# A change to a kernel

A Trainium2 kernel in raw Bass. Each change is traced through the code before it is run; then its result is given, and at the end why.

## The inputs

From the reference program:

~~~python
D_MODEL = 1024
BATCH = 1
SEQ = 128
DEPTH = 2
DEC_BATCH = 1
DEC_SEQ = 512
PAST_LEN = 128
GRID_W = 64
N_HEADS = 8
N_KV = 2
HEAD_DIM = 64
GQA = N_HEADS // N_KV
WINDOW = 128
BLOCK = 128
ATT_SCALE = HEAD_DIM ** -0.5
ROPE_BASE = 10000.0
ROPE_PAIRS = HEAD_DIM // 4
DN_HEADS = 4
DK = 128
DV = 128
DN_CONV = 5
CHUNK = 64
N_DIR = 2
ATT_Q = N_HEADS * HEAD_DIM
ATT_KV = N_KV * HEAD_DIM
DN_QK = DN_HEADS * DK
DN_V = DN_HEADS * DV
DN_CONV_CH = 2 * DN_QK + DN_V
MIX_WIDTH = ATT_Q + DN_V
IN_DIM = ATT_Q + 2 * ATT_KV + DN_CONV_CH + DN_V + 2 * N_DIR * DN_HEADS
SPLIT_POINTS = (ATT_Q, ATT_Q + ATT_KV, ATT_Q + 2 * ATT_KV, ATT_Q + 2 * ATT_KV + DN_CONV_CH,
                ATT_Q + 2 * ATT_KV + DN_CONV_CH + DN_V,
                ATT_Q + 2 * ATT_KV + DN_CONV_CH + DN_V + N_DIR * DN_HEADS)
N_EXPERTS = 16
N_GROUPS = 4
EXPERTS_PER_GROUP = N_EXPERTS // N_GROUPS
TOP_K = 2
D_FF = 512
EPS = 1e-6
kernel_name = "hybrid_swa_gdn_grouped_moe_diffusion_step"
~~~

The reference program's inputs, by name, type and shape:

~~~text
x_prompt: float32 [1, 128, 1024]
x_sample: float32 [1, 512, 1024]
cache_k: float32 [1, 2, 128, 2, 64]
cache_v: float32 [1, 2, 128, 2, 64]
state_dn: float32 [1, 2, 2, 4, 128, 128]
c: float32 [1, 1024]
c_ctx: float32 [1024]
w_ada: float32 [2, 1024, 6144]
b_ada: float32 [2, 6144]
norm_attn: float32 [2, 1024]
norm_ffn: float32 [2, 1024]
w_in: float32 [2, 1024, 2832]
conv_w: float32 [2, 5, 1536]
a_log: float32 [2, 2, 4]
dt_bias: float32 [2, 2, 4]
q_norm: float32 [2, 64]
k_norm: float32 [2, 64]
sink: float32 [2, 8]
o_norm: float32 [2, 128]
w_out: float32 [2, 1024, 1024]
router_w: float32 [1024, 16]
router_bias: float32 [16]
w_gate: float32 [2, 16, 1024, 512]
w_up: float32 [2, 16, 1024, 512]
w_down: float32 [2, 16, 512, 1024]
~~~

## The kernel

This version passes the check below. Parts that the changes do not touch are left out, as marked.

~~~python
from contextlib import ExitStack
import concourse.bass as bass
from concourse import mybir
import math
import numpy as np
ALU = mybir.AluOpType
ACT = mybir.ActivationFunctionType
AX = mybir.AxisListType
F32 = mybir.dt.float32
I32 = mybir.dt.int32
F32R = mybir.dt.float32r
P = 128
D = 1024
KD = D // P
# ... lines 15 to 19 left out
NH, NKV, HD = 8, 2, 64
GQA = NH // NKV
NDIR, DH, DK = 2, 4, 128
# ... lines 23 to 25 left out
ATT_Q, ATT_KV = NH * HD, NKV * HD
# ... lines 27 to 32 left out
FF = 512
KF = FF // P
# ... lines 35 to 40 left out
PIECES, PIECE = 6, 2048
# ... lines 42 to 78 left out
    at, cols, out = 0, {}, []
# ... lines 80 to 93 left out
class Phase:
# ... lines 95 to 98 left out
    def sem(self, name):
        s = self.ctx.enter_context(self.nc.semaphore(f"{self.name}_{name}_{self.l}"))
        self.sems.append(s)
        return s
# ... lines 103 to 114 left out
        self.eng, self.sem, self.n = eng, sem, 0
# ... lines 116 to 119 left out
def col(ap, n=P):
# ... lines 121 to 128 left out
        self.G, self.A, self.bank = G, A, bank
# ... lines 130 to 168 left out
def setup_phase(nc, A, G):
    with ExitStack() as ctx:
        ph = Phase(nc, ctx, "setup")
# ... lines 172 to 174 left out
        first = FirstRows(ph, G, A, 2)
# ... lines 176 to 224 left out
                dve.tensor_copy(G.beforeb[:, :], G.c("before"))
# ... lines 226 to 235 left out
def x_stats(ph, G, l, act, junk, ready):
    sq, lns = ph.sem("x_sq_done"), ph.sem("x_ln_done")
# ... lines 238 to 246 left out
class Adaln:
    def __init__(self, ph, G, A, l, which, hi_of, lo_of, rows, junk):
        self.ph, self.G, self.A, self.l, self.which, self.hi_of, self.lo_of = ph, G, A, l, which, hi_of, lo_of
# ... lines 250 to 252 left out
        self.scaled, self.h_ready = ph.sem("h_scaled"), ph.sem("h_ready")
        self.turned, self.act_took, self.dve_took = ph.sem("h_turned"), ph.sem("act_took"), ph.sem("dve_took")
    def act_take(self, act, t):
        for half in range(2):
            act.wait_ge(self.turned, 2 * t + half + 1)
            act.activation(self.hi_of(t, half), self.turned_half(t, half), ACT.Copy).then_inc(self.act_took, 1)
    def turned_half(self, t, half):
        return self.G.ps[:, 2 * (t % 2) + half, :].rearrange("p (k n) -> p k n", k=4)
    def dve_rows(self, dve, t):
        G, c, b = self.G, int(t > 0), t % self.nrow
        if t == 0:
            dve.wait_ge(G.mod_in, 32 * (self.l + 1))
        if t >= self.nrow:
            dve.wait_ge(self.turned, 2 * (t - self.nrow) + 2)
# ... lines 267 to 270 left out
    def dve_take(self, dve, t):
        for half in range(2):
            dve.wait_ge(self.act_took, 2 * t + half + 1)
            dve.tensor_tensor(self.lo_of(t, half), self.turned_half(t, half), self.hi_of(t, half).bitcast(F32),
                              ALU.subtract).then_inc(self.dve_took, 1)
    def pe_tile(self, pe, t):
# ... lines 277 to 279 left out
        for half in range(2):
            for k in range(4):
                at = (4 * half + k) * P
                tr = pe.transpose(self.G.ps[:, 2 * (t % 2) + half, k * P:(k + 1) * P],
                                  self.rows[:, t % self.nrow, at:at + P], self.G.c("ident"))
            tr.then_inc(self.turned, 1)
class Joined:
    def __init__(self, ph, G, A, l, R, place):
        self.G, self.A, self.l, self.R, self.place = G, A, l, R, place
        self.got = [ph.dma_sem(G.soft[f"y_got{t}"]) for t in range(NT)]
        self.first, self.both, self.gated, self.added = (ph.sem(n) for n in ("y_first", "y_both", "y_gated", "x_added"))
        self.sq, self.lns, self.rstd_ready = (ph.sem(n) for n in ("x_sq_done", "x_ln_done", "x_rstd_ready"))
# ... lines 292 to 299 left out
    def act_first(self, act, t):
        a = self.place(t, 0)
        act.wait_ge(self.got[t], 32)
        act.activation(a, a, ACT.Copy, scale=self.R.gates[:, 0, t:t + 1]).then_inc(self.first, 1)
# ... lines 304 to 311 left out
    def dve_sum(self, dve, t):
        G, a, b = self.G, self.place(t, 0), self.place(t, 1)
        if t == 0:
            dve.wait_ge(G.gate_in, 16 * self.l)
        dve.wait_ge(self.first, t + 1)
# ... lines 317 to 322 left out
def projection_phase(nc, l, A, G, M, before):
    QKH = NH + NKV
    NQK = 2 * DH
    with ExitStack() as ctx:
        ph = Phase(nc, ctx, "projection", l)
# ... lines 328 to 337 left out
        RS, RC = 2, 2
        at = [0]
# ... lines 340 to 349 left out
        xa, lo, hi, nb, lnb = (ph.sb(n, [P, NT, NDIR * DH]) for n in ("xa", "lo", "hi", "nb", "lnb"))
# ... lines 351 to 375 left out
        loaded = [ph.sem(f"in_loaded{i}") for i in range(RS)]
# ... lines 377 to 379 left out
        s_ = {n: ph.sem(n) for n in names}
# ... lines 381 to 384 left out
        def take_turn(op, eng, n, sem, **kw):
            eng.wait_ge(s_["turn_p"], n + 1)
            bank = G.ps[:, 4 + n % 4, :]
# ... lines 388 to 391 left out
            ins.then_inc(s_[sem], 1)
# ... lines 393 to 411 left out
        def low_block(dve, n):
            dve.wait_ge(s_["w_hi"], n + 1)
            dve.tensor_tensor(raw_block(n, ring_r), raw_block(n), high_block(n).bitcast(F32), ALU.subtract).then_inc(s_["w_lo"], 1)
        with nc.Block() as block:
# ... lines 416 to 450 left out
            def _(pe):
                def rows(g, tiles, between=None):
                    r0 = {QG: 0, KVG: NT, ZG: 2 * NT}[g]
                    for t in tiles:
                        r = r0 + t
                        if t == 0:
                            pe.wait_ge(s_["w_lo"], {QG: QB, KVG: CB0, ZG: len(blocks)}[g])
# ... lines 458 to 460 left out
                        for k in range(KD):
                            if k == KD // 2 and between is not None:
                                ada.pe_tile(pe, between)
                            hi, lo = h_hi[:, k, t * P:(t + 1) * P], h_low(k, t, t + 1)[:, 0, :]
                            w_hi, w_lo = high_of(g)[:, k, 0:n], ring_r[:, g % RS, k, 0:n]
# ... lines 466 to 469 left out
                def q_turn(n):
# ... lines 471 to 475 left out
                    bank = G.ps[:, 4 + n % 4, :]
                    if n < NT:
                        for k in range(GQA):
                            tr = pe.transpose(bank[:, k * P:(k + 1) * P], G.qkv[:, n, 2 * k * HD:2 * (k + 1) * HD], G.c("ident"))
                    else:
                        u = n - NT
                        tr = pe.transpose(bank[:, 0:P], kctx[:, :] if u == NT else G.qkv[:, u, ATT_Q:ATT_Q + ATT_KV], G.c("ident"))
                    tr.then_inc(s_["turn_p"], 1)
# ... lines 484 to 491 left out
                for ct in range(CT):
                    g = C0G + ct // 4
                    pe.wait_ge(s_["w_lo"], CB0 + ct + 1)
                    if ct >= 2:
                        pe.wait_ge(s_["chan_taken"], 2 * (ct - 1))
                    w_hi, w_lo = high_block(CB0 + ct), raw_block(CB0 + ct, ring_r)
# ... lines 498 to 527 left out
                for which, sem, taken in ((2, "vt_p", "v_taken"), (1, "kt_p", "k_taken")):
                    for t in range(NT):
# ... lines 530 to 533 left out
                        for h in range(DH):
                            tr = pe.transpose(G.ps[:, 2 * (which - 1) + t % 2, h * P:(h + 1) * P],
                                              G.qkvT[:, which * DH + h, tok0(t):tok0(t) + P], G.c("ident"))
                        tr.then_inc(s_[sem], 1)
            @block.scalar
            def _(act):
                def take_row(r):
# ... lines 541 to 549 left out
                    act.activation(dst, src, ACT.Copy).then_inc(s_["row_taken"], 1)
# ... lines 551 to 565 left out
                def high(n):
# ... lines 567 to 572 left out
                    act.activation(high_block(n), raw_block(n), ACT.Copy).then_inc(s_["w_hi"], 1)
# ... lines 574 to 611 left out
                for ct in range(CT):
# ... lines 613 to 617 left out
                    act.activation(raw[:, ct % RC, 2 + LAT:2 + LAT + P], G.ps[:, b, P:2 * P], ACT.Copy).then_inc(s_["chan_taken"], 1)
# ... lines 619 to 621 left out
                    act.activation(cvs[:, ct % RC, :], raw[:, ct % RC, 0:OUTL], ACT.Copy, scale=cwT[:, ct:ct + 1]).then_inc(s_["tap0"], 1)
# ... lines 623 to 636 left out
                act.activation(lo[:, :, :], lo[:, :, :], ACT.Exp).then_inc(s_["e1"], 1)
# ... lines 638 to 640 left out
                act.activation(lo[:, :, :], lo[:, :, :], ACT.Ln, bias=1.0).then_inc(s_["l1"], 1)
# ... lines 642 to 653 left out
                for t in range(NT):
                    act.wait_ge(s_["vt_p"], t + 1)
                    act.activation(M.vrow[:, t, :], G.ps[:, 2 + t % 2, :], ACT.Copy).then_inc(s_["v_taken"], 1)
            @block.vector
            def _(dve):
# ... lines 659 to 756 left out
                dve.tensor_tensor(lo[:, :, :], lo[:, :, :], hi[:, :, :], ALU.subtract).then_inc(s_["x_ready"], 1)
# ... lines 758 to 776 left out
                dve.tensor_tensor(M.dec[:, :, :, :], M.gtot[:, :, :, :], M.cum[:, :, :, :], ALU.subtract).then_inc(s_["gc_read"], 1)
# ... lines 778 to 786 left out
class Units:
    STRIP, N = 32, 128
    NU = 6 * D // 512
    def __init__(self, ph, G, A, l):
        self.G, self.A, self.l = G, A, l
# ... lines 792 to 795 left out
        at = (KD - NT) * 512
# ... lines 797 to 800 left out
        self.cleared, self.small_in, self.loaded, self.done, self.ready = (
            ph.sem(n) for n in ("ada_cleared", "ada_small_in", "ada_in", "ada_done", "mod_ready"))
        self.out = [ph.sem(f"mod_out{i}") for i in range(2)]
        self.out_in = ph.sem("out_weights_in")
    def bank(self, j=None):
# ... lines 806 to 827 left out
    def all_transfers(self, sp):
        for i in range(len(self.todo)):
            if i:
                sp.wait_ge(self.done, i)
# ... lines 832 to 841 left out
    def load_out_weights(self, sp):
        w = self.A.w_out[self.l]
        sp.wait_ge(self.done, len(self.todo))
        for k in range(ATT_Q // P):
            for h in range(2):
                for kv in range(NKV):
                    first = (kv * GQA + k) * HD
                    sp.dma_start(self.out_weights(k, h)[kv * HD:(kv + 1) * HD, :],
                                 w[first:first + HD, h * 512:(h + 1) * 512]).then_inc(self.out_in, 16)
# ... lines 851 to 853 left out
    def products(self, pe, n):
# ... lines 855 to 864 left out
        at, rows = l * self.NU + u, DEPTH * self.NU
# ... lines 866 to 868 left out
        mm.then_inc(self.done, 1)
    def take(self, dve, n):
        i = self.of_pair(n)
        if i is None:
            return
        if i >= 2:
            dve.wait_ge(self.out[i % 2], 32 * (i // 2))
        dve.wait_ge(self.done, i + 1)
        if self.todo[i] in self.scales:
            dve.scalar_tensor_tensor(out=self.rows[:, i % 2, :], in0=self.bank(), scalar=1.0, in1=self.gains[:, self.scales.index(self.todo[i]), :],
                                     op0=ALU.add, op1=ALU.mult).then_inc(self.ready, 1)
        else:
            dve.tensor_copy(self.rows[:, i % 2, :], self.bank()).then_inc(self.ready, 1)
def mixer_phase(nc, l, A, G, M):
# ... lines 883 to 886 left out
    with ExitStack() as ctx:
        ph = Phase(nc, ctx, "mixer", l)
# ... lines 889 to 908 left out
        s_ = {n: ph.sem(n) for n in names}
# ... lines 910 to 927 left out
        bank = lambda b: G.ps[:, b, :].rearrange("p (h n) -> p h n", h=DH)
        blocks = lambda b, c=0: G.ps[:, b, 256 * c:256 * (c + 1)].rearrange("p (h n) -> p h n", h=DH)
        with nc.Block() as block:
# ... lines 931 to 944 left out
            def _(pool):
# ... lines 946 to 950 left out
                for s in range(NT):
# ... lines 952 to 962 left out
                    for d in range(2):
# ... lines 964 to 969 left out
                        pool.tensor_tensor(Sg[:, d], S[:, st, d], col(M.gtot[:, d, tt[d], :]), ALU.mult).then_inc(s_["sg_done"], 1)
# ... lines 971 to 977 left out
            def _(pe):
# ... lines 979 to 997 left out
                def turn(n):
                    t, j, run = pair(n)
                    pe.wait_ge(s_["norm_done"], n + 1)
                    if n:
                        pe.wait_ge(s_["out_done"], n)
                    for kv in range(NKV):
                        for i in range(len(run)):
                            tr = pe.transpose(G.ps[:, 6 + kv, i * P:(i + 1) * P], pr[:, kv, i * P:(i + 1) * P], G.c("ident"))
                    tr.then_inc(s_["pt_p"], 1)
# ... lines 1007 to 1023 left out
                def four(b, lhsT, rhs, sem):
                    for h in range(DH):
                        mm = pe.matmul(G.ps[:, b, h * P:(h + 1) * P], lhsT(h), rhs(h), start=True, stop=True)
                    mm.then_inc(s_[sem], 1)
                def eight(b, c, lhsT, rhs, sem):
# ... lines 1029 to 1032 left out
                    mm.then_inc(s_[sem], 1)
                for s in range(NT):
# ... lines 1035 to 1057 left out
                    for v in range(LV):
# ... lines 1059 to 1069 left out
                        for d in range(2):
                            pe.wait_ge(s_["t1_done"], lev(s, v, d))
                            if v:
                                pe.wait_ge(s_["y_done"], lev(s, v - 1, d, LV - 1))
# ... lines 1074 to 1117 left out
            def _(act):
# ... lines 1119 to 1126 left out
                def take(n):
                    nk = len(pair(n)[2]) * P
                    act.wait_ge(s_["pt_p"], n + 1)
                    act.activation(pT[:, :, 0:nk], G.ps[:, 6:8, 0:nk], ACT.Copy).then_inc(s_["pt_taken"], 1)
# ... lines 1131 to 1133 left out
                for s in range(NT):
# ... lines 1135 to 1143 left out
                    for d in range(2):
                        act.wait_ge(s_["x0_p"], at(s, d))
                        act.activation(flat(X[:, d]), G.ps[:, d, 0:256], ACT.Copy).then_inc(s_["x0_done"], 1)
                    for v in range(LV):
                        for d in range(2):
                            act.wait_ge(s_["t1_p"], lev(s, v, d))
                            act.activation(flat(T1[:, d]), G.ps[:, d, 0:256], ACT.Copy).then_inc(s_["t1_done"], 1)
# ... lines 1151 to 1156 left out
                    act.activation(flat(T1L[:, :, :]), G.ps[:, 2, 0:256], ACT.Copy, scale=-1.0).then_inc(s_["t1l_done"], 1)
# ... lines 1158 to 1165 left out
                    for d in range(2):
                        act.wait_ge(s_["u2_done"], at(s, d))
                        act.activation(flat(w[:, d]), G.ps[:, d, :], ACT.Copy).then_inc(s_["w_done"], 1)
# ... lines 1169 to 1172 left out
            def _(dve):
# ... lines 1174 to 1200 left out
                for s in range(NT):
                    tt, st, n0 = tiles(s), 0 if s == 0 else 1, s * PER
                    sc = lambda a, d: col(a[:, d, tt[d], :])
                    for d in range(2):
                        dve.wait_ge(s_["g_p"], at(s, d))
# ... lines 1206 to 1214 left out
                    for d in range(2):
                        dve.wait_ge(s_["kq_p"], at(s, d))
                        dve.tensor_tensor(QK[:, d], bank(2 + d), E[:, d], ALU.mult).then_inc(s_["qk_done"], 1)
                    stats(n0)
                    for v in range(LV):
                        for d in range(2):
# ... lines 1221 to 1225 left out
                            dve.tensor_tensor(X[:, d], X[:, d], blocks(d, 1), ALU.subtract).then_inc(s_["x_done"], 1)
                            dve.wait_ge(s_["yy_p"], lev(s, v, d))
                            if v:
                                dve.wait_ge(s_["y_done"], lev(s, v - 1, d, LV - 1))
                            else:
                                dve.wait_ge(s_["y0_done"], at(s, d))
                            if v < LV - 1:
                                dve.tensor_tensor(Y[:, d], Y[:, d], blocks(2 + d), ALU.subtract).then_inc(s_["y_done"], 1)
# ... lines 1234 to 1249 left out
                    for d in range(2):
                        dve.wait_ge(s_["ks_p"], at(s, d))
                        ch.link(dve.tensor_tensor(z[:, d], bank(d), sc(M.ecum, d), ALU.mult))
                        dve.tensor_tensor(z[:, d], M.vrow[:, tt[d], :].rearrange("p (h n) -> p h n", h=DH), z[:, d],
                                          ALU.subtract).then_inc(s_["z_done"], 1)
                    stats(n0 + 2)
                    for d in range(2):
                        dve.wait_ge(s_["xz_p"], at(s, d))
                        dve.tensor_tensor(u2[:, d], bank(d), sc(M.dec, d), ALU.mult).then_inc(s_["u2_done"], 1)
                    norm(n0 + 2)
                    for d in range(2):
                        dve.wait_ge(s_["ds_p"], at(s, d))
                        dve.wait_ge(s_["sg_done"], at(s, d))
                        dve.tensor_tensor(S[:, st, d], Sg[:, d], bank(2 + d), ALU.add).then_inc(s_["st_done"], 1)
# ... lines 1264 to 1275 left out
def tail_phase(nc, l, A, G, M, R):
    with ExitStack() as ctx:
        ph = Phase(nc, ctx, "tail", l)
        KA = ATT_Q // P
        NR = 2 * NT
        BM, BL, BO, NOB, BX = 0, 1, 2, 3, 6
        wo, gate, tmp, gain = (G.carve(a, s) for a, s in ((KA * D, (KD - KA, D)), (KD * D, (2, D)), ((KD + 2) * D, (2, 512)), ((KD + 3) * D, (DK,))))
# ... lines 1283 to 1286 left out
        def pool_of(buffer):
            flat, at = buffer, [0]
            def take(*shape):
                at[0] += math.prod(shape)
                view = flat[:, at[0] - math.prod(shape):at[0]]
                if len(shape) == 1:
                    return view
                names = "abcd"[:len(shape)]
                return view.rearrange(f"p ({' '.join(names)}) -> p {' '.join(names)}", **dict(zip(names, shape)))
# ... lines 1296 to 1322 left out
        names = ("wd_in gain_in gate_in mrow_in row2_in rt_in raw_in h_out0 h_out1 h_out2 chain sq_done ss_done ln_done rs_done z_done mix_ready turned "
                 "m_took out_p mul_done x_done xt_p x_took x_sq ms_done lnx rstd_done scaled h_ready mrow_p mcol_done rwc_done "
                 "brow_p brow_done logit_p lg_done sig_done sel_ready cnt_p pos_p nch_done base_p hot_done idx_p idx_ready").split()
        s_ = {n: ph.sem(n) for n in names}
        with nc.Block() as block:
            @block.sync
            def _(sp):
# ... lines 1330 to 1340 left out
                sp.dma_start(gate, A.mod_rows[l][:, 2 * D:3 * D].partition_broadcast(P)).then_inc(s_["gate_in"], 16)
# ... lines 1342 to 1345 left out
                for j in range(2, PIECES):
# ... lines 1347 to 1351 left out
                sp.wait_ge(s_["raw_in"], 16 * PIECES)
            @block.gpsimd
            def _(pool):
                pool.wait_ge(s_["turned"], NT)
# ... lines 1356 to 1358 left out
                pool.indirect_dma_start(out=R.xg, out_offset=None, in_=A.h_table,
                                        in_offset=bass.IndirectOffsetOnAxis(ap=R.idx[:, 0:1], axis=0)).then_inc(G.soft["gathered"], 16)
            @block.tensor
            def _(pe):
                def part(r, first):
                    t, h = r // 2, r % 2
                    for k in range(KA) if first else range(KA, KD):
                        src = M.aT[:, k, :] if first else mT[:, k - KA, :]
                        w = M.out_weights(k, h) if first else wo[:, k - KA, h * 512:(h + 1) * 512]
# ... lines 1368 to 1370 left out
                def turn(t):
                    pe.wait_ge(s_["mix_ready"], t + 1)
                    if t:
                        pe.wait_ge(s_["m_took"], t)
                    for k in range(DH):
                        tr = pe.transpose(G.ps[:, BM, k * P:(k + 1) * P], M.o[:, t, k * P:(k + 1) * P], G.c("ident"))
                    tr.then_inc(s_["turned"], 1)
                def x_turn(r):
# ... lines 1379 to 1382 left out
                    for k in range(4):
                        at = (4 * h + k) * P
                        tr = pe.transpose(G.ps[:, BX + r % 2, k * P:(k + 1) * P], G.x[:, t, at:at + P], G.c("ident"))
                    tr.then_inc(s_["xt_p"], 1)
# ... lines 1387 to 1398 left out
                turn(0)
# ... lines 1400 to 1407 left out
                for r in range(NR):
# ... lines 1409 to 1414 left out
                    if r % 2 == 0 and r // 2 + 1 < NT:
                        turn(r // 2 + 1)
# ... lines 1417 to 1445 left out
            def _(act):
                def take_m(t):
                    act.wait_ge(s_["turned"], t + 1)
                    act.activation(mT[:, :, t * P:(t + 1) * P], G.ps[:, BM, :].rearrange("p (k n) -> p k n", k=DH),
                                   ACT.Copy).then_inc(s_["m_took"], 1)
                def take_x(r):
                    t, h = r // 2, r % 2
                    act.wait_ge(s_["xt_p"], r + 1)
                    act.activation(hT[h][:, :, t * P:(t + 1) * P], G.ps[:, BX + r % 2, :].rearrange("p (k n) -> p k n", k=4),
                                   ACT.Copy).then_inc(s_["x_took"], 1)
# ... lines 1456 to 1466 left out
                for r in range(NR):
# ... lines 1468 to 1482 left out
                    elif t:
                        store(t - 1)
                act.activation(warm[:, 1:2], G.eps[:, :], ACT.Sigmoid)
                last = (NT - 1) % 3
                act.wait_ge(s_["scaled"], NT)
                act.wait_ge(s_["rstd_done"], NT)
                act.activation(rows[:, last, :], rows[:, last, :], ACT.Copy, scale=rstd[:, NT - 1:NT]).then_inc(s_["scaled"], 1)
# ... lines 1490 to 1495 left out
            def _(dve):
                ch = Chain(dve, s_["chain"])
                def gated(t):
                    o = M.o[:, t, :].rearrange("p (h n) -> p h n", h=DH)
                    ch.link(dve.tensor_tensor(o, o, col(rs[:, t, :]), ALU.mult))
                    ch.link(dve.tensor_tensor(o, o, row(gain, DH), ALU.mult))
                    dve.tensor_tensor(M.o[:, t, :], M.o[:, t, :], G.z[:, t, :], ALU.mult).then_inc(s_["mix_ready"], 1)
                def add(r):
                    t, h = r // 2, r % 2
                    dve.wait_ge(s_["out_p"], r + 1)
                    dve.tensor_tensor(tmp[:, r % 2, :], G.ps[:, BO + r % NOB, :], gate[:, int(t > 0), h * 512:(h + 1) * 512],
# ... lines 1507 to 1539 left out
                for c in range(2):
                    ins = dve.tensor_tensor(rwc[:, c], rw[:, :, :], col(mcol[:, (2 + c) * KD:(3 + c) * KD], NE), ALU.mult)
# ... lines 1542 to 1551 left out
                for r in range(NR):
# ... lines 1553 to 1556 left out
                    elif t + 2 < NT:
# ... lines 1558 to 1562 left out
                last = NT - 1
                dve.wait_ge(s_[f"h_out{last % 3}"], 16)
                dve.tensor_tensor(rows[:, last % 3, :], G.x[:, last, :], scale[:, 1, :], ALU.mult).then_inc(s_["scaled"], 1)
                dve.wait_ge(s_["xt_p"], NR)
                dve.tensor_copy(hT[1][:, :, last * P:T], G.ps[:, BX + 1, :].rearrange("p (k n) -> p k n", k=4)).then_inc(s_["x_took"], 1)
                dve.wait_ge(s_["logit_p"], NT - 1)
                dve.wait_ge(s_["rstd_done"], NT - 1)
                ch.link(dve.tensor_tensor(lg[:, 0:last, :], G.ps[:, BL, 0:last * NE].rearrange("p (t e) -> p t e", e=NE),
                                          col(rstd[:, 0:last], NE), ALU.mult))
                dve.tensor_tensor(lg[:, 0:last, :], lg[:, 0:last, :], brow[:, 0:last, :], ALU.add).then_inc(s_["lg_done"], 1)
                dve.wait_ge(s_["logit_p"], NT)
                dve.wait_ge(s_["rstd_done"], NT)
                dve.scalar_tensor_tensor(out=lg[:, last, :], in0=G.ps[:, BM, 0:NE], scalar=rstd[:, last:NT], in1=brow[:, last, :],
# ... lines 1576 to 1584 left out
                dve.tensor_tensor(by4(sel), rank[:, :, :], col(gsel[:, :, :].rearrange("p t g -> p (t g)"), EPG),
                                  ALU.mult).then_inc(s_["sel_ready"], 1)
                dve.wait_ge(s_["scaled"], NT + 1)
                dve.tensor_tensor(rows[:, last % 3, :], rows[:, last % 3, :], shift[:, 1, :], ALU.add).then_inc(s_["h_ready"], 1)
# ... lines 1589 to 1599 left out
                ch.link(dve.tensor_tensor(sAB[:, 0, :], sum2[:, :], sAB[:, 1, :], ALU.subtract))
                ch.link(dve.tensor_tensor(ge[:, :, :], col(pairs(sAB), MAXC + 1), row(G.c("bounds"), 2 * NT), ALU.is_ge))
                dve.tensor_reduce(cidx[:, :], ge[:, :, 1:], AX.X, ALU.add)
                ch.link(dve.tensor_tensor(onec[:, :, :], ge[:, :, 0:MAXC], ge[:, :, 1:], ALU.subtract))
                ch.link(dve.scalar_tensor_tensor(out=pp[:, :], in0=cidx[:, :], scalar=-float(P), in1=pairs(sAB), op0=ALU.mult, op1=ALU.add))
                dve.tensor_tensor(onep, row(G.c("places"), 2 * NT), col(pp[:, :], P), ALU.is_equal)
# ... lines 1606 to 1612 left out
                dve.tensor_scalar(R.last[:, :], G.ps[:, BX + 1, 33:33 + NE], -1.0, None, ALU.add)
                dve.tensor_tensor(tmp2[:, 0, :], base[:, 1:], base[:, 0:NE], ALU.subtract)
# ... lines 1615 to 1620 left out
                for n in range(2):
                    ch.link(dve.tensor_tensor(bi[:, :, :], slot[:, :, :], col(sAB[:, n, :], NE), ALU.is_equal))
                    ch.link(dve.tensor_tensor(bi[:, :, :], bi[:, :, :], sc[:, :, :], ALU.mult))
                    ch.link(dve.tensor_reduce(R.gates[:, n, :], bi[:, :, :], AX.X, ALU.add))
                ch.link(dve.tensor_tensor(den[:, :], R.gates[:, 0, :], R.gates[:, 1, :], ALU.add))
                ch.link(dve.reciprocal(den[:, :], den[:, :]))
                for n in range(2):
                    ch.link(dve.tensor_tensor(R.gates[:, n, :], R.gates[:, n, :], den[:, :], ALU.mult))
        ph.close()
def expert_phase(nc, l, A, G, R):
    with ExitStack() as ctx:
        ph = Phase(nc, ctx, "expert", l)
        raw = R.raw
        w_hi = ph.sb("w_hi", [P, PIECES, PIECE], F32R)
        w_lo = ph.sb("w_lo", [P, PIECES, PIECE], F32R)
        xg = R.xg
        h_hi = ph.sb("hid_hi", [P, KF * P], F32R)
        ph.sb("unused", [P, XG_GAP])
        ph.sb("place_of_xg", [P, D])
        ph.sb("unused2", [P, X_GAP])
        x_hi, x_lo = (ph.sb(n, [P, KD * P], F32R) for n in ("x_hi", "x_lo"))
        h_lo = ph.sb("hid_lo", [P, KF * P], F32R)
        sg = ph.sb("sg", [P, FF])
        hid = ph.sb("hid", [P, FF])
        y = ph.sb("y", [P, D])
# ... lines 1646 to 1660 stand in the diff
            def expert(e, final):
                n = eng.value_load(R.chunks[0:1, bass.ds(e, 1)], min_val=1, max_val=NT)
                base = eng.value_load(R.base[0:1, bass.ds(e, 1)], min_val=0, max_val=MAXC - 1)
                with eng.If(n > 1):
                    with eng.Fori(0, NT - 1) as c:
                        with eng.If(n > c + 1):
                            chunk(e, nc.s_assert_within(base + c, 0, MAXC - 1), False, final)
                chunk(e, eng.value_load(R.last[0:1, bass.ds(e, 1)], min_val=0, max_val=MAXC - 1), True, final)
            with eng.Fori(0, NE - 1) as e:
                expert(e, False)
            expert(NE - 1, True)
        with nc.Block() as block:
            @block.sync
            def _(sp):
                with sp.Fori(0, NE - 1) as e:
                    for j in range(PIECES):
                        sp.wait_ge(w_lo_done, e * PIECES + (j + 1))
                        sp.dma_start(raw[:, j, :], piece_of(A, l, e + 1, j)).then_inc(raw_in[j], 16)
                if l + 1 < DEPTH:
                    sp.wait_ge(w_lo_done, (NE - 1) * PIECES + 4)
                    load_first(sp, A, G, l + 1, True, True)
                sp.wait_ge(w_lo_done, (NE - 1) * PIECES + 5)
                sp.dma_start(G.gate_view, A.mod_rows[l][:, 5 * D:6 * D].partition_broadcast(P)).then_inc(G.gate_in, 16)
            @block.gpsimd
            def _(pool):
                def gather_next(k):
                    pool.wait_ge(xt_p, k + 2)
                    pool.sem_inc(passed, 1)
                    pool.tensor_copy(cur[:, :], R.idx[:, bass.ds(k + 1, 1)]).then_inc(picked, 1)
                    pool.wait_ge(picked, k + 1)
                    pool.sem_inc(passed, 1)
                    pool.indirect_dma_start(out=xg[:, :], out_offset=None, in_=A.h_table,
                                            in_offset=bass.IndirectOffsetOnAxis(ap=cur[:, 0:1], axis=0)).then_inc(gathered, 16)
                for_experts(pool, lambda e, k, last, final: gather_next(k))
                total = pool.value_load(R.base[0:1, NE:NE + 1], min_val=1, max_val=MAXC)
                pool.wait_ge(gathered, total * 16 + 16)
# ... lines 1697 to 1743 stand in the diff
                            pe.wait_ge(w_lo_done, e * PIECES + (j + 1))
                        if q % HQ == 0:
                            pe.wait_ge(h_hi_done, k * 2 + (q // HQ + 1))
                        for h in range(2):
                            w = slice(q % 2 * D + h * 512, q % 2 * D + (h + 1) * 512)
                            pe.matmul(G.ps[:, 5 + h, :], h_hi[:, at], w_hi[:, j, w], start=(q == 0), stop=False)
                            pe.matmul(G.ps[:, 5 + h, :], h_hi[:, at], w_lo[:, j, w], start=False, stop=False)
                        if q % HQ == 0:
                            pe.wait_ge(h_lo_done, k * 2 + (q // HQ + 1))
# ... lines 1753 to 1808 stand in the diff
                total = act.value_load(R.base[0:1, NE:NE + 1], min_val=1, max_val=MAXC)
                act.wait_ge(y_out, total * 16 + 16)
# ... lines 1811 to 1826 stand in the diff
                    def next_lo(j):
# ... lines 1828 to 1850 stand in the diff
def combine_phase(nc, l, A, G, R):
    with ExitStack() as ctx:
        ph = Phase(nc, ctx, "combine", l)
        yy = ph.sb("yy", [P, NT, 2, D])
        gate = G.gate_view
        got = [ph.dma_sem(G.soft[f"y_got{t}"]) for t in range(NT)]
        first, both, gated, added, x_out = (ph.sem(n) for n in ("first", "both", "gated", "added", "x_out"))
        with nc.Block() as block:
            @block.sync
            def _(sp):
                for t in range(NT):
                    dst = A.y_prompt[0] if t == 0 else A.y_sample[0][(t - 1) * P:t * P, :]
                    sp.wait_ge(added, t + 1)
                    sp.dma_start(dst, G.x[:, t, :]).then_inc(x_out, 16)
                sp.wait_ge(x_out, 16 * NT)
            @block.gpsimd
            def _(pool):
                for t in range(NT):
                    for n in range(2):
                        pool.indirect_dma_start(out=yy[:, t, n, :], out_offset=None, in_=A.y_table,
                                                in_offset=bass.IndirectOffsetOnAxis(ap=R.slots[:, n, t:t + 1], axis=0))\
                            .then_inc(got[t], 16)
# ... lines 1873 to 1875 left out
            def _(act):
                for t in range(NT):
                    act.wait_ge(got[t], 32)
                    act.activation(yy[:, t, 0, :], yy[:, t, 0, :], ACT.Copy, scale=R.gates[:, 0, t:t + 1]).then_inc(first, 1)
            @block.vector
            def _(dve):
                dve.wait_ge(G.gate_in, 16 * (l + 1))
                for t in range(NT):
                    a, b = yy[:, t, 0, :], yy[:, t, 1, :]
                    dve.wait_ge(first, t + 1)
# ... lines 1886 to 1888 left out
                    dve.tensor_tensor(b, b, gate[:, int(t > 0), :], ALU.mult).then_inc(gated, 1)
# ... lines 1890 to 1894 left out
def build(nc, A, const_cols, n_const, layers=DEPTH):
    with ExitStack() as top:
        def sb(name, shape, dt=F32, ctx=top):
            return ctx.enter_context(nc.sbuf_tensor(name, shape, dt))
        G = Names()
        G.ps = top.enter_context(nc.psum_tensor("ps", [P, 8, 512], F32))
        G.const = sb("consts_sb", [P, n_const])
        G.c = lambda name: G.const[:, const_cols[name][0]:const_cols[name][1]]
        G.x = sb("x_sb", [P, NT, D])
        G.eps, G.lnq = sb("eps", [P, 1]), sb("lnq", [P, 1])
        G.zero = sb("zero", [P, ZERO])
        G.eyeb, G.maskb = sb("eye_bf", [P, P], BF16), sb("mask_bf", [P, 2, P], BF16)
        G.onesb, G.beforeb = sb("ones_bf", [P, P], BF16), sb("before_bf", [P, P], BF16)
# ... lines 1908 to 1910 left out
        G.raw_r = rounded("shared_r", [P, PIECES * PIECE])
        G.raw = sb("shared", [P, PIECES * PIECE])
# ... lines 1913 to 1918 left out
        G.carve = carve
        G.first_view = carve(0, (KD, 512))
        G.mod_view = [carve(KD * 512 + n * 2 * D, (2, D)) for n in range(2)]
        G.gate_view = carve(4 * PIECE, (2, D))
        G.rstd = sb("rstd", [P, layers, NT])
        G.q_in, G.mod_in, G.gate_in = (top.enter_context(nc.semaphore(n)) for n in ("first_weights_in", "first_rows_in", "gate_rows_in"))
        G.y_zero = top.enter_context(nc.semaphore("y_zero"))
        G.condT = sb("condT", [P, KD, FirstRows.STRIP])
        G.const_cols = const_cols
        G.soft = {n: top.enter_context(nc.semaphore(n)) for n in
                  ["gathered"] + [f"y_got{t}" for t in range(NT)]}
# ... lines 1930 to 1936 left out
        for l, R in enumerate(choices):
            with ExitStack() as moe:
                R.chunks = sb(f"chunks_{l}", [P, NE], I32, ctx=moe)
                R.base = sb(f"chunk_base_{l}", [P, NE + 1], I32, ctx=moe)
                R.last = sb(f"last_chunk_{l}", [P, NE], I32, ctx=moe)
                R.idx = sb(f"slot_tokens_{l}", [P, MAXC + 1], I32, ctx=moe)
                R.raw = G.carve(0, (PIECES, PIECE))
# ... lines 1944 to 1994 left out
~~~

## The check

Each version is built for the chip and then run in the instruction-level simulator with its race detector on. The run must end, and the outputs must be finite and agree with the reference within bounds. A version can fail by a data race, a semaphore race, a deadlock, NaN or inf, wrong values, a read of memory that it has not written, or a refusal by the build. The simulator fills memory that was never written with NaN and refuses most reads of bytes that still belong to an earlier tile.

## Change 1, to the kernel above

~~~diff
--- before.py
+++ after.py
@@ -1646,15 +1646,17 @@
         cur = ph.sb("cur_idx", [P, 1], I32)
         warm = ph.sb("warm", [P, 1])
         raw_in = [ph.sem(f"raw_in{j}") for j in range(PIECES)]
-        picked, g_p, u_p, xt_p, ht_p, y_p, half_used, w_hi_done, w_lo_done = (
-            ph.sem(n) for n in "picked g_p u_p xt_p ht_p y_p half_used w_hi_done w_lo_done".split())
-        sg_done, hid_done, x_hi_done, x_lo_done, h_hi_done, h_lo_done, ya, yd, y_out, passed = (
-            ph.sem(n) for n in "sg_done hid_done x_hi_done x_lo_done h_hi_done h_lo_done ya yd y_out passed".split())
+        picked, g_half, g_p, u_half, u_p, xt_p, ht_p, d_half, y_p, w_hi_done, w_lo_done = (
+            ph.sem(n) for n in "picked g_half g_p u_half u_p xt_p ht_p d_half y_p w_hi_done w_lo_done".split())
+        sg_done, hid_done, x_hi_done, x_lo_done, h_hi_done, h_lo_done, y_done, y_out, passed = (
+            ph.sem(n) for n in "sg_done hid_done x_hi_done x_lo_done h_hi_done h_lo_done y_done y_out passed".split())
         gathered = ph.dma_sem(G.soft["gathered"])
         turned = G.ps[:, 2:4, :].rearrange("p b n -> p (b n)")
         HQ = KF // 2
         def half_of(a, m):
             return a.rearrange("p (n q) -> p n q", q=KF)[:, :, m * HQ:(m + 1) * HQ]
+        def x_half(m):
+            return slice(m * KD // 2 * P, (m + 1) * KD // 2 * P)
         def hid_turned(m):
             return G.ps[:, 4 + 3 * m, 0:HQ * P]
         def for_experts(eng, chunk):
@@ -1697,47 +1699,59 @@
                 pool.sem_inc(passed, 1)
             @block.tensor
             def _(pe):
-                def turn(k, first, until):
-                    if first == 0:
-                        pe.wait_ge(gathered, k * 16 + 16)
-                    for n in range(first, until):
+                def turn(k):
+                    pe.wait_ge(gathered, k * 16 + 16)
+                    for n in range(KD):
                         tr = pe.transpose(turned[:, n * P:(n + 1) * P], xg[:, n:D:KD], G.c("ident"))
-                    if until == KD:
-                        tr.then_inc(xt_p, 1)
+                    tr.then_inc(xt_p, 1)
                 def hid_turn(k, m):
                     pe.wait_ge(hid_done, k * 2 + (m + 2))
                     for n in range(HQ):
                         q = m * HQ + n
                         tr = pe.transpose(hid_turned(m)[:, n * P:(n + 1) * P], hid[:, q:FF:KF], G.c("ident"))
                     tr.then_inc(ht_p, 1)
-                def product(bank, hi, lo, j, col, first, last):
-                    w = slice(col, col + 512)
-                    pe.matmul(bank, hi, w_hi[:, j, w], start=first, stop=False)
-                    pe.matmul(bank, hi, w_lo[:, j, w], start=False, stop=False)
-                    return pe.matmul(bank, lo, w_hi[:, j, w], start=False, stop=last)
+                def product(bank, q, j):
+                    w, at = slice(q % 4 * FF, q % 4 * FF + 512), slice(q * P, (q + 1) * P)
+                    pe.matmul(bank, x_hi[:, at], w_hi[:, j, w], start=(q == 0), stop=False)
+                    pe.matmul(bank, x_hi[:, at], w_lo[:, j, w], start=False, stop=False)
+                    return pe.matmul(bank, x_lo[:, at], w_hi[:, j, w], start=False, stop=(q == KD - 1))
+                def gate(q):
+                    return product(G.ps[:, 0, :], q, q // 4)
+                def up(q):
+                    return product(G.ps[:, 1, :], q, 2 + q // 4)
+                def gate_head(e, k, between):
+                    pe.wait_ge(x_lo_done, k * 2 + 1)
+                    pe.wait_ge(w_lo_done, e * PIECES + 1)
+                    for q in range(4):
+                        mm = gate(q)
+                        if q in between:
+                            between[q]()
+                    mm.then_inc(g_half, 1)
                 for s in (u_p, xt_p, ht_p, y_p):
                     pe.sem_inc(s, 1)
-                turn(0, 0, KD)
+                turn(0)
+                gate_head(0, 0, {})
                 def chunk(e, k, last, final):
-                    pe.wait_ge(x_lo_done, k + 1)
+                    pe.wait_ge(x_lo_done, k * 2 + 2)
+                    pe.wait_ge(w_lo_done, e * PIECES + 2)
+                    for q in range(4, KD):
+                        mm = gate(q)
+                    mm.then_inc(g_p, 1)
+                    turn(k + 1)
                     pe.wait_ge(hid_done, k * 2 + 1)
-                    for n, done in ((0, g_p), (1, u_p)):
-                        for q in range(KD):
-                            j = 2 * n + q // 4
-                            if q % 4 == 0:
-                                pe.wait_ge(w_lo_done, e * PIECES + (j + 1))
-                            at = slice(q * P, (q + 1) * P)
-                            mm = product(G.ps[:, n, :], x_hi[:, at], x_lo[:, at], j, q % 4 * FF, q == 0, q == KD - 1)
-                            if last and q == 3:
-                                mm.then_inc(half_used, 1)
-                        mm.then_inc(done, 1)
-                    turn(k + 1, 0, 4)
-                    hid_turn(k, 0)
-                    turn(k + 1, 4, 6)
-                    hid_turn(k, 1)
-                    turn(k + 1, 6, KD)
-                    pe.wait_ge(ya, k + 1)
-                    pe.wait_ge(yd, k + 1)
+                    for q in range(KD):
+                        if q % 4 == 0:
+                            pe.wait_ge(w_lo_done, e * PIECES + (3 + q // 4))
+                        mm = up(q)
+                        if q % 4 == 3:
+                            mm.then_inc((u_half, u_p)[q // 4], 1)
+                    if last and final:
+                        hid_turn(k, 0)
+                        hid_turn(k, 1)
+                    else:
+                        pe.wait_ge(sg_done, k + 1)
+                        gate_head(e + 1 if last else e, k + 1, {1: lambda: hid_turn(k, 0), 2: lambda: hid_turn(k, 1)})
+                    pe.wait_ge(y_done, k + 1)
                     for q in range(KF):
                         j, at = 4 + q // 2, slice(q * P, (q + 1) * P)
                         if q % 2 == 0:
@@ -1753,56 +1767,54 @@
                         for h in range(2):
                             w = slice(q % 2 * D + h * 512, q % 2 * D + (h + 1) * 512)
                             mm = pe.matmul(G.ps[:, 5 + h, :], h_lo[:, at], w_hi[:, j, w], start=False, stop=(q == KF - 1))
-                            if q == KF - 1:
-                                mm.then_inc(y_p, 1)
-                        if last and q == 1:
-                            mm.then_inc(half_used, 1)
+                        if q % 2:
+                            mm.then_inc((d_half, y_p)[q // 2], 1)
                 for_experts(pe, chunk)
             @block.scalar
             def _(act):
-                def take(k):
-                    act.wait_ge(xt_p, k + 2)
-                    act.wait_ge(u_p, k + 1)
-                    act.activation(x_hi[:, :], turned, ACT.Copy).then_inc(x_hi_done, 1)
+                def take(m):
+                    act.activation(x_hi[:, x_half(m)], turned[:, x_half(m)], ACT.Copy).then_inc(x_hi_done, 1)
                 def split(j):
                     act.activation(w_hi[:, j, :], raw[:, j, :], ACT.Copy).then_inc(w_hi_done, 1)
-                act.sem_inc(ya, 1)
+                act.sem_inc(y_done, 1)
                 act.sem_inc(y_out, 16)
                 split(0)
                 act.wait_ge(xt_p, 2)
-                act.activation(x_hi[:, :], turned, ACT.Copy).then_inc(x_hi_done, 1)
+                for m in range(2):
+                    take(m)
                 for j in range(1, PIECES):
                     split(j)
                 def chunk(e, k, last, final):
                     def next_hi(j):
                         if last and not final:
                             act.wait_ge(raw_in[j], e * 16 + 16)
-                            if j % 2 == 0:
-                                act.wait_ge(half_used, e * 3 + (j // 2 + 1))
-                            elif j < 5:
-                                act.wait_ge((g_p, u_p)[j // 2], k + (1 + j // 2))
-                            else:
-                                act.wait_ge(y_p, k * 2 + 3)
+                            act.wait_ge((g_half, g_p, u_half, u_p, d_half, y_p)[j], k + (1, 1, 1, 2, 1, 2)[j])
                             split(j)
                     act.activation(warm[:, :], G.eps[:, :], ACT.Silu)
+                    next_hi(0)
                     act.wait_ge(g_p, k + 1)
                     act.wait_ge(hid_done, k * 2 + 1)
                     act.activation(sg[:, :], G.ps[:, 0, :], ACT.Silu).then_inc(sg_done, 1)
-                    for j in range(3):
-                        next_hi(j)
-                    act.wait_ge(y_p, k * 2 + 1)
+                    next_hi(1)
+                    if not (last and final):
+                        act.wait_ge(xt_p, k + 3)
+                        act.wait_ge(u_half, k + 1)
+                        take(0)
+                    next_hi(2)
+                    if not (last and final):
+                        act.wait_ge(u_p, k + 2)
+                        take(1)
+                    act.wait_ge(y_p, k + 1)
                     for m in range(2):
                         act.wait_ge(ht_p, k * 2 + (m + 2))
                         act.activation(h_hi[:, m * HQ * P:(m + 1) * HQ * P], hid_turned(m), ACT.Copy).then_inc(h_hi_done, 1)
-                    take(k + 1)
                     next_hi(3)
                     next_hi(4)
-                    act.wait_ge(y_p, k * 2 + 3)
+                    act.wait_ge(y_p, k + 2)
                     act.wait_ge(y_out, k * 16 + 16)
-                    act.activation(y[:, 0:512], G.ps[:, 5, :], ACT.Copy).then_inc(ya, 1)
+                    act.activation(y[:, :], G.ps[:, 5:7, :].rearrange("p b n -> p (b n)"), ACT.Copy).then_inc(y_done, 1)
                     next_hi(5)
-                    act.wait_ge(ya, k + 2)
-                    act.wait_ge(yd, k + 2)
+                    act.wait_ge(y_done, k + 2)
                     dst = A.y_table.rearrange("(c p) n -> c p n", p=P)[bass.ds(k, 1)].rearrange("a p n -> p (a n)")
                     act.dma_start(dst, y[:, :]).then_inc(y_out, 16)
                 for_experts(act, chunk)
@@ -1811,16 +1823,17 @@
                 act.sem_inc(passed, 1)
             @block.vector
             def _(dve):
-                def take(k):
-                    dve.wait_ge(x_hi_done, k + 1)
-                    dve.tensor_tensor(x_lo[:, :], turned, x_hi[:, :].bitcast(F32), ALU.subtract).then_inc(x_lo_done, 1)
+                def take(k, m):
+                    dve.wait_ge(x_hi_done, k * 2 + (m + 1))
+                    dve.tensor_tensor(x_lo[:, x_half(m)], turned[:, x_half(m)], x_hi[:, x_half(m)].bitcast(F32),
+                                      ALU.subtract).then_inc(x_lo_done, 1)
                 def split(e, j):
                     dve.wait_ge(w_hi_done, e * PIECES + (j + 1))
                     dve.tensor_tensor(w_lo[:, j, :], raw[:, j, :], w_hi[:, j, :].bitcast(F32), ALU.subtract).then_inc(w_lo_done, 1)
-                for s in (hid_done, yd):
-                    dve.sem_inc(s, 1)
+                dve.sem_inc(hid_done, 1)
                 split(0, 0)
-                take(0)
+                for m in range(2):
+                    take(0, m)
                 for j in range(1, PIECES):
                     split(0, j)
                 def chunk(e, k, last, final):
@@ -1828,23 +1841,21 @@
                         if last and not final:
                             split(e + 1, j)
                     next_lo(0)
+                    if not (last and final):
+                        take(k + 1, 0)
                     dve.wait_ge(sg_done, k + 1)
                     dve.wait_ge(u_p, k + 2)
                     dve.wait_ge(ht_p, k * 2 + 1)
                     for m in range(2):
                         dve.tensor_tensor(half_of(hid[:, :], m), half_of(sg[:, :], m), half_of(G.ps[:, 1, :], m),
                                           ALU.mult).then_inc(hid_done, 1)
+                    if not (last and final):
+                        take(k + 1, 1)
                     for m in range(2):
                         at = slice(m * HQ * P, (m + 1) * HQ * P)
                         dve.wait_ge(h_hi_done, k * 2 + (m + 1))
                         dve.tensor_tensor(h_lo[:, at], hid_turned(m), h_hi[:, at].bitcast(F32), ALU.subtract).then_inc(h_lo_done, 1)
-                    take(k + 1)
-                    for j in range(1, 3):
-                        next_lo(j)
-                    dve.wait_ge(y_p, k * 2 + 3)
-                    dve.wait_ge(y_out, k * 16 + 16)
-                    dve.tensor_copy(y[:, 512:1024], G.ps[:, 6, :]).then_inc(yd, 1)
-                    for j in range(3, PIECES):
+                    for j in range(1, PIECES):
                         next_lo(j)
                 for_experts(dve, chunk)
         ph.close()
~~~

### Trace

1. Hunks in order.
   - Names: `half_used`, `ya`, `yd` go; `g_half`, `u_half`, `d_half`, `y_done` come (19 semaphores become 20). `x_half(m)` is added.
   - PE: `turn(k)` is whole. The gate product (bank 0) splits into `gate_head` (q 0-3) and a rest (q 4-7). The head of k+1 is issued in chunk k with `hid_turn` (banks 4, 7) inside. Up stays in bank 1.
   - PE down (banks 5, 6): `d_half` fires after q=1, and `y_p` once after q=3.
   - ACT: `take(m)` per half of `turned` (banks 2, 3), moved earlier; new `next_hi` waits; one copy of banks 5 and 6 into `y`.
   - DVE: `take(k, m)` per half; the y copy is removed; `next_lo(1..5)` come last.

2. Shapes. `x_half(0)` is 0:512 and `x_half(1)` is 512:1024, since `m * KD // 2 * P` is 512m. These are exactly banks 2 and 3. In `product`, q 0-3 reads x columns 0:512, and weight columns `q % 4 * FF` run 0, 512, 1024, 1536 within 2048. Up uses pieces 2 and 3. The `y` copy has 1024 elements on both sides, ACT may read PSUM, and `turned` already has the same two-bank view. All operands are legal.

3. Start. PE raises `u_p, xt_p, ht_p, y_p` to 1; `turn(0)` waits gathered 16 and gives `xt_p`=2. ACT: split(0), `xt_p` 2, then two takes, so `x_hi_done`=2. DVE: split(0,0), takes, `x_lo_done`=2. `gate_head(0, 0, {})` waits `x_lo_done` 1 and `w_lo_done` 1, both reached without PE, and leaves `g_half`=1. `hid_done`=1, `y_done`=1, `y_out`=16.

4. Chunk k=0 on PE. `x_lo_done` 2 and `w_lo_done` 2, rest of gate, `g_p`=1. Can `turn(1)` overwrite `turned` too soon? `x_lo_done` 2 means DVE read both halves, and ACT read each before (`x_hi_done`). Closed. `turn(1)` waits gathered 32; Pool's `gather_next(0)` needs only `xt_p` 2. `xt_p` becomes 3. `hid_done` 1 is met; up runs, `u_half`=1, `u_p`=2.

5. Does `take(0)` on ACT overwrite x halves in use? It waits `xt_p` k+3 (3 at k=0) and `u_half` k+1. Half 0 is last read by up q=3, whose matmul raises `u_half`; the Trainium skill (TensorE page) says matmuls complete in program order, so earlier reads are covered too. Half 1 waits `u_p` k+2, after up q=7. DVE's older read of `x_hi` is covered by PE's earlier `x_lo_done` waits. The `x_lo` write follows `x_hi_done` 2k+3 and 2k+4, hence the same PE events. For k=5 the takes give 13 and 14, and DVE `take(6, m)` waits `6 * 2 + (m + 1)`, 13 and 14. The counts agree.

6. Is bank 0 safe when `gate_head(k+1)` starts it? PE waits `sg_done` k+1, incremented by the Silu that reads bank 0. Only then does `start=(q == 0)` write. Between head and rest, PE writes banks 4, 7, 5 and 6 only, so the partial sum and its written-bits in bank 0 stand: the Trainium skill (PSUM page) bounds a clearing to the output's bank. The rest of the group has start False. Closed.

7. Bank 1: DVE's hid reads end with `hid_done` 2k+3, and the next up waits `(k+1)*2+1` = 2k+3. Banks 4 and 7: `hid_turn(k, m)` follows down of k-1, which waited for both `h_lo_done` values, and DVE took those after ACT's `h_hi_done`. ACT on bank 7 may overlap DVE on bank 4, and ACT on bank 3 may overlap DVE on bank 2; the banks differ. Banks 5 and 6: down waits `y_done` k+1, and the copy of chunk k makes it k+2. Banks close.

8. SBUF. `hid` is rewritten after `ht_p` 2k+1, both transposes of k-1. `sg` is rewritten after `hid_done` 2k+1. `h_hi` waits `y_p` k+1: with the single increment, y_p is 1 + k after k downs, so the halved constants match. `h_lo` follows `h_hi_done`. `y` waits `y_out` k*16+16, and its DMA waits `y_done` k+2. Removing DVE's y copy took its `y_p` and `y_out` waits with it; do any remaining DVE writes need them? `w_lo[5]` does, and it follows `w_hi_done`, raised by ACT's split(5) after `y_p` k+2. Covered.

9. Weights at a last chunk k. Piece 0: `g_half` k+1, which the head of chunk k raised (1 at k=0). Piece 1: `g_p` k+1. Piece 2: `u_half` k+1. Piece 3: `u_p` k+2. Piece 4: `d_half` k+1, at q=1 after both h. Piece 5: `y_p` k+2. Each is the last reader of its piece under this expert. Could the advanced head read old or half-written weights? It waits `w_lo_done` at `(e+1)*6+1`, split(e+1, 0), and no later head of expert e exists because `last` is true. On a non-last chunk it uses e and finds the count already met. ACT splits in order 0..5 and DVE likewise, so the counts name the pieces. SP refills raw piece j only after the previous split of j.

10. Is there a cycle? In chunk k ACT does `next_hi(0)` (`g_half` already there, raw from SP, which depends only on earlier splits), sg after `g_p`, `next_hi(1)`, then waits `xt_p` k+3 and `u_half`. PE reaches both without ACT's work of this chunk: up needs `hid_done` 2k+1 and `w_lo_done` 6e+3, 6e+4, all from earlier chunks. DVE: `next_lo(0)` needs ACT split 0; `take(k+1, 0)` needs ACT take(0); hid needs sg and `u_p`. PE's head needs `sg_done`, `x_lo_done` 2k+3 and `next_lo(0)`, all before DVE's hid. Its q=1 and q=2 callbacks need `hid_done` 2k+2 and 2k+3, which DVE gives without the head finishing.

11. Continue: DVE's `take(k+1, 1)` needs ACT take(1), which stands before ACT's `ht_p` wait. ACT h_hi needs `hid_turn`; DVE h_lo follows; PE down needs h values and `y_done` k+1. ACT `next_hi(4)` needs `d_half`, reached with h_hi and h_lo half 0 only, both issued before it. DVE's `next_lo(1)` needs ACT's early split 1, and `next_lo(5)` needs `y_p`, after which PE needs nothing from DVE's tail in this chunk. Next chunk's rest waits for `w_lo_done` 2 of its expert, supplied there. No cycle.

12. Last chunk of the last expert: PE does `turn(k+1)` and both hid turns without a head; ACT and DVE skip the takes under the same `last and final`. No wait misses an increment: `turn` uses the extra gather, which Pool issues for every k. Non-last chunks of expert 15 have last False on all three engines and take the full path. Each expert ends with one `last` chunk, even at n=1, so k continues by one across experts.

13. Semaphore races: `y_done`, `x_hi_done` are raised by ACT only; `g_half`, `u_half`, `d_half`, `y_p` by PE only; `x_lo_done` by DVE only. No wait can be met by a different engine's increment. Wait expressions `(k+1)*2+1` and `(e+1)*6+1` have the form that `turn(k + 1)` and `split(e + 1, j)` used. `ph.close` is left out; the count grows by one.

14. Weighing: no fault found. The riskiest new access is the head of chunk k+1 starting bank 0 and reading half 0 while chunk k is unfinished; `pe.wait_ge(sg_done, k + 1)` and the `x_lo_done` wait in `gate_head` close it. Remaining doubt lies in long interleavings and unseen helper lines. The forecast is a pass.

Verdict before the run: it passes the check (chance of passing: 90 in 100).

### Result

The version passed the check. It also gave the right result on a Trainium2 chip.

## Why change 1 passed

A near version deadlocked:

~~~text
DeadlockException: Deadlock detected!
simulate(): machine quiescent with 5 timeline(s) still parked — deadlock:
  The program has branches, so an instruction said to be still to come may never run.
  Core 0: PE is stuck at I-16323 (EventSemaphore, just before kernel.py:1715): expert_x_lo_done_1 (Sem237) is 34 and must be >= 36. Everything found on this core that adds to it has run; DVE I-16872 (TensorTensor, kernel.py:1828) is the last in program order.
[cut]
~~~

From that version to this one:

~~~diff
--- before.py
+++ after.py
@@ -1746,5 +1746,5 @@
                         if q % 4 == 3:
                             mm.then_inc((u_half, u_p)[q // 4], 1)
-                    if final:
+                    if last and final:
                         hid_turn(k, 0)
                         hid_turn(k, 1)
@@ -1797,10 +1797,10 @@
                     act.activation(sg[:, :], G.ps[:, 0, :], ACT.Silu).then_inc(sg_done, 1)
                     next_hi(1)
-                    if not final:
+                    if not (last and final):
                         act.wait_ge(xt_p, k + 3)
                         act.wait_ge(u_half, k + 1)
                         take(0)
                     next_hi(2)
-                    if not final:
+                    if not (last and final):
                         act.wait_ge(u_p, k + 2)
                         take(1)
@@ -1842,5 +1842,5 @@
                             split(e + 1, j)
                     next_lo(0)
-                    if not final:
+                    if not (last and final):
                         take(k + 1, 0)
                     dve.wait_ge(sg_done, k + 1)
@@ -1850,5 +1850,5 @@
                         dve.tensor_tensor(half_of(hid[:, :], m), half_of(sg[:, :], m), half_of(G.ps[:, 1, :], m),
                                           ALU.mult).then_inc(hid_done, 1)
-                    if not final:
+                    if not (last and final):
                         take(k + 1, 1)
                     for m in range(2):
~~~

The easiest place to break was the skip at the end of the pipeline. Each chunk k now prepares chunk k+1: PE issues `gate_head`, ACT issues `take(0)` and `take(1)`, and DVE issues `take(k + 1, 0)` and `take(k + 1, 1)`. Only the very last chunk may skip this. `if last and final:` on PE and `if not (last and final):` on ACT and DVE say so.

The near version tested `final` alone. `expert(NE - 1, True)` passes `final` as True to every chunk of the last expert, including those its `Fori` issues with `last` False. Such a chunk still has a successor, which then lacks its operand.

The message fits. The chunk body waits `pe.wait_ge(x_lo_done, k * 2 + 2)`; 36 gives k = 17. The value 34 is 2 × 17, the takes of chunks 0 to 16. So chunk 16 skipped the takes for chunk 17, although chunk 17 followed. That chunk 16 was a non-last chunk of the last expert follows from the code. The last DVE instruction found to add, I-16872, is likely the `tensor_tensor` of `take`. The rule comes from the code: each chunk that has a successor must produce two increments of `x_lo_done` for it.

The trace in hindsight. The forecast was right. Step 12 decided it: "Non-last chunks of expert 15 have last False on all three engines and take the full path" is exactly what the near version lacked. Step 14 ranked the early start of bank 0 as riskiest instead.

Step 3 is false where it says "both reached without PE". `w_lo_done` 1 needs no PE work, but `x_lo_done` 1 does: ACT's first take waits `xt_p` 2, which PE's `turn(0)` raises. `turn(0)` is issued before the head, so no cycle arises.

Step 13 left the omitted lines of `ph.close` open; the result settles that the 20 named semaphores build. The pass, on the simulator and separately on the chip, also settles step 14's doubt about long interleavings for these inputs.

To carry over. When a chunk loop is changed so that each chunk prepares the next, check that the skip condition holds for the single last chunk only, and run by hand a last expert with more than one chunk, comparing the producer's count with the consumer's wait.
